# A change to a kernel

A Trainium2 kernel in Tile. Each change is traced through the code before it is run; then its result is given, and at the end why.

## The inputs

From the reference program:

~~~python
D_MODEL = 1024
BATCH = 1
SEQ = 256
DEPTH = 1
HEAD_DIM = 64
N_SWA_HEADS = 8
N_SWA_KV = 2
WINDOW = 128
BLOCK = 128
N_DSA_HEADS = 4
N_IDX_HEADS = 4
IDX_DIM = 64
TOPK_MAX = 256
N_MEM_HEADS = 4
MEM_LEN = 256
N_BRANCH = 3
D_FF = 4 * D_MODEL
ROPE_THETA = 10000.0
EPS = 1e-6
SWA_WIDTH = N_SWA_HEADS * HEAD_DIM
SWA_KV_WIDTH = N_SWA_KV * HEAD_DIM
DSA_WIDTH = N_DSA_HEADS * HEAD_DIM
MEM_WIDTH = N_MEM_HEADS * HEAD_DIM
IN_SPLITS = (SWA_WIDTH, SWA_KV_WIDTH, SWA_KV_WIDTH,
             DSA_WIDTH, HEAD_DIM, HEAD_DIM,
             N_IDX_HEADS * IDX_DIM, IDX_DIM, N_IDX_HEADS,
             MEM_WIDTH, N_BRANCH * D_MODEL)
D_IN = sum(IN_SPLITS)
DEPTH_2 = 2
N_A_LAYERS = DEPTH_2 // 2
N_B_LAYERS = DEPTH_2 - N_A_LAYERS
DN_ALPHA = (2.0 * DEPTH_2) ** 0.25
DN_BETA = (8.0 * DEPTH_2) ** -0.25
LN_EPS = 1e-5
FFN_DIM = int(math.ceil(8 * D_MODEL / 3 / 256)) * 256
SGU_HIDDEN = 4 * D_MODEL
SGU_HALF = SGU_HIDDEN // 2
SGU_GROUPS = 8
SGU_CHUNK = 128
N_HEADS = 16
def setup_inputs(seed=0):
    out = dict(first_inputs(seed))
    for name, value in second_inputs(seed + 1).items():
        if name != "x":
            out[name + "_2"] = value
    return out
def setup_inputs(seed=0):
    import zlib
    import numpy as np
    out = dict(_drawn_inputs(seed))
    spreads = {}
    factors = {'g_mix': 3.291,
     'b_gate': 8.0,
     'sinks': 23.624,
     'g_mem': 8.0,
     'g_mlp': 3.131,
     'g_final': 2.758,
     'rel_table_2': 4.062,
     'sgu_ln_g_2': 8.0,
     'sgu_ln_b_2': 51.02,
     'sgu_b_s_2': 4.737,
     'cmp_b1_2': 22.891}
    for name, (base, spread) in spreads.items():
        noise = np.random.default_rng([zlib.crc32(name.encode()), seed]).standard_normal(out[name].shape)
        drawn = base * np.exp(spread * noise) if base else spread * noise
        out[name] = jnp.asarray(drawn.astype(out[name].dtype))
    for name, factor in factors.items():
        out[name] = (out[name] * factor).astype(out[name].dtype)
    return out
~~~

## The kernel

This version passes the check below. Parts that the changes do not touch are left out, as marked.

~~~python
import math
from contextlib import ExitStack
import numpy as np
import concourse.bass as bass
import concourse.tile as tile
from concourse import mybir
import concourse._compat as _compat
def _quiet(msg, *args, **kwargs):
    pass
_compat.warn_once_per_call_stack = _quiet
_compat.log.warn_once_per_call_stack = _quiet
try:
    bass.log.warn_once_per_call_stack = _quiet
except Exception:
    pass
F32 = mybir.dt.float32
F32R = mybir.dt.float32r
I32 = mybir.dt.int32
AF = mybir.ActivationFunctionType
OP = mybir.AluOpType
AX = mybir.AxisListType
S = 256
D = 1024
KT = 8
EPS = 1e-6
LN_EPS = 1e-5
ALPHA = float(np.float32(4.0 ** 0.25))
BIG = 1e30
REPL = -3e38
class Null:
    def __getattr__(self, n):
        return self
    def __call__(self, *a, **k):
        return self
    def __getitem__(self, i):
        return self
    def __enter__(self):
        return self
    def __exit__(self, *a):
        return False
def flat(t):
    return t.rearrange("p a b -> p (a b)")
def consts():
# ... lines 44 to 53 left out
    hot = np.zeros((128, 384))
# ... lines 55 to 69 left out
class Stream:
    def __init__(self, nc, raw, hi, lo, specs, ahead_dma, ahead_prep):
        self.nc, self.raw, self.hi, self.lo = nc, raw, hi, lo
        self.dry = specs is None
        self.specs = [] if self.dry else specs
        self.i = self.nd = self.np = 0
        self.ad, self.ap = ahead_dma, ahead_prep
        self.r, self.t = {}, {}
    def load(self):
        ap, a, b = self.specs[self.nd]
        r = self.raw.tile([128, a, b], F32, name="wr")
        self.nc.sync.dma_start(r, ap)
        self.r[self.nd] = r
        self.nd += 1
    def prep(self):
# ... lines 85 to 87 left out
        for i in range(2):
            v = r[:, i * a // 2:(i + 1) * a // 2]
            h = self.hi.tile([128, a // 2, b], F32R, name="wh")
            l = self.lo.tile([128, a // 2, b], F32R, name="wl")
# ... lines 92 to 96 left out
    def pump(self):
        if self.dry:
            return
        n = len(self.specs)
        while self.nd < min(n, self.i + self.ad):
            self.load()
        while self.np < min(n, self.i + self.ap):
            self.prep()
    def get(self, w, r0, nk, c0, c1, pump=True):
        if self.dry:
            ap = w[r0:r0 + nk * 128, c0:c1].rearrange("(k p) n -> p k n", p=128)
            self.specs.append((ap, nk, c1 - c0))
            return [(Null(), Null()), (Null(), Null())]
        self.i += 1
        if pump or self.np < self.i:
            self.pump()
        return self.t.pop(self.i - 1)
class Ker:
    def __init__(self, tc, nc, I, C, ccols, out, specs):
        self.tc, self.nc, self.I, self.C, self.cc, self.out, self.specs = tc, nc, I, C, ccols, out, specs
        self.dry = specs is None
    def pool(self, name, bufs=1, **k):
        return Null() if self.dry else self.tc.tile_pool(name=name, bufs=bufs, **k)
    def run(self, stop=None):
        self.stop = stop
        with ExitStack() as es:
            P = lambda n, b=1, **k: es.enter_context(self.pool(n, b, **k))
# ... lines 124 to 133 left out
    def bank(self, tag="u"):
        return self.ps.tile([128, 512], F32, name=tag, tag=tag)
    def big(self, shape, dt=F32):
        return self.bp.tile(shape, dt, name="big", tag="big")
    def med(self, shape, dt=F32):
        return self.mp.tile(shape, dt, name="med", tag="med")
    def t2(self, shape, dt=F32):
        return self.tp.tile(shape, dt, name="t2", tag="t2")
    def small(self, n=1, name="s"):
        return self.sm.tile([128, n], F32, name=f"{name}{n}", tag=f"{name}{n}")
    def new_xT(self):
        return self.big([128, KT, S], F32R), self.big([128, KT, S], F32R)
    def load_cst(self, n, pool):
        a, b = self.cc[n]
        self.c[n] = pool.tile([128, b - a], F32, name="c_" + n)
        self.nc.scalar.dma_start(self.c[n], self.C[:, a:b])
    def cst(self, n):
        return self.c[n]
    def col(self, n, k):
        g, r = self.vec[n]
        return self.vt[g][:, r + k:r + k + 1]
    def dump(self, name, rows):
        if self.stop == name:
            for t in range(2):
                self.nc.sync.dma_start(self.out[0, t * 128:(t + 1) * 128], rows(t))
            return True
    def const(self):
# ... lines 161 to 164 left out
        self.ident = self.cst("ident")
        self.vec, self.vt = {}, []
        for g, names in enumerate((("ln_g_2", "ln_b_2", "g_mix", "g_mem", "g_mlp", "g_final"),
# ... lines 168 to 179 left out
            t = self.cp.tile([128, 128], F32, name=f"vt{g}")
            nc.vector.tensor_copy(t[:, :r], ps[:, :r])
            self.vt.append(t)
    def mm3(self, out, lh, ll, rh, rl, start, stop, **k):
        mm = self.nc.tensor.matmul
        mm(out, lh, rh, start=start, stop=False, **k)
        mm(out, lh, rl, start=False, stop=False, **k)
        mm(out, ll, rh, start=False, stop=stop, **k)
    def up(self, w, xh, xl, ps):
        for f in range(2):
            o = ps[:, f * S:(f + 1) * S]
            fs = slice(f * 128, (f + 1) * 128)
            for k in range(KT):
                wh, wl = w[k // 4]
                self.mm3(o, wh[:, k % 4, fs], wl[:, k % 4, fs], xh[:, k], xl[:, k], k == 0, k == KT - 1)
    def row(self, ws, xh, xl, out, t):
        ts = slice(t * 128, (t + 1) * 128)
        k = 0
        nk = KT // len(ws)
        for wh, wl in ws:
            for i in range(nk):
                self.mm3(out, xh[:, k, ts], xl[:, k, ts], wh[:, i], wl[:, i], k == 0, k == KT - 1)
                k += 1
    def down(self, w, hh, hl, acc, t, first, last):
        ts = slice(t * 128, (t + 1) * 128)
        mm = self.nc.tensor.matmul
        for k, (wh, wl) in enumerate(w):
            st, en = first and k == 0, last and k == 1
            for a, b, s, e in ((hh, wh, st, False), (hh, wl, False, False), (hl, wh, False, en)):
                for n in range(2):
                    mm(acc[t][n], a[:, k, ts], b[:, 0, n * 512:(n + 1) * 512], start=s, stop=e)
    def down_last(self, ws, hs, acc, t):
        ts = slice(t * 128, (t + 1) * 128)
        for n, c0, c1 in ((0, 0, 512), (1, 0, 256), (1, 256, 512)):
            for i, (w, (hh, hl)) in enumerate(zip(ws, hs)):
                for k, (wh, wl) in enumerate(w):
                    ns = slice(n * 512 + c0, n * 512 + c1)
                    self.mm3(acc[t][n][:, c0:c1], hh[:, k, ts], hl[:, k, ts], wh[:, 0, ns], wl[:, 0, ns], False,
                             i == 1 and k == 1, skip_group_check=c0 > 0)
    def split(self, h, l, x):
        self.nc.scalar.copy(h, x)
        self.nc.vector.tensor_sub(l, x, h.bitcast(F32))
    def rsqrt(self, nh):
        nc = self.nc
        y, a = self.small(name="nwy"), self.small(name="nwa")
        nc.vector.tensor_scalar(y.bitcast(I32), nh.bitcast(I32), -0.5, 519526879.0, op0=OP.mult, op1=OP.add)
        for _ in range(3):
            nc.vector.tensor_scalar(a, y, y, nh, op0=OP.mult, op1=OP.mult)
            nc.vector.tensor_scalar(y, a, 1.5, y, op0=OP.add, op1=OP.mult)
        return y
    def rms_rows(self, x, n, part=None):
        nc = self.nc
        mv, nh = self.stats(x, D, part), self.small(name="nh")
        nc.vector.tensor_scalar(nh, mv[:, 0:1], mv[:, 0:1], mv[:, 1:2], op0=OP.mult, op1=OP.add)
        nc.vector.tensor_scalar(nh, nh, -0.5, -0.5 * EPS, op0=OP.mult, op1=OP.add)
        y = self.rsqrt(nh)
        for h in range(2):
            hs = slice(h * 512, (h + 1) * 512)
            nc.vector.tensor_scalar(n[:, hs], x[:, hs], y, None, op0=OP.mult)
    def stats(self, x, width, part=None):
        nc = self.nc
        cuts = [0, 512, 768, 1024] if width == D else list(range(0, width + 1, 512))
        m = len(cuts) - 1
        st, mv = self.small(m * 6, "bst"), self.small(2, "bmv")
        for i, (c0, c1) in enumerate(zip(cuts, cuts[1:])):
            if part:
                part(c0, c1)
            nc.vector.bn_stats(st[:, 6 * i:6 * i + 6], x[:, c0:c1])
        nc.vector.bn_aggr(mv, st)
        return mv
    def ln_rows(self, x, width, part=None):
        nc = self.nc
        mv, nh = self.stats(x, width, part), self.small(name="nh")
        nc.vector.tensor_scalar(nh, mv[:, 1:2], -0.5, -0.5 * LN_EPS, op0=OP.mult, op1=OP.add)
        y = self.rsqrt(nh)
        for c in range(0, width, 512):
            nc.vector.tensor_scalar(x[:, c:c + 512], x[:, c:c + 512], mv[:, 0:1], y, op0=OP.subtract, op1=OP.mult)
# ... lines 257 to 259 left out
        ts = slice(t * 128, (t + 1) * 128)
# ... lines 261 to 296 left out
    def accs(self):
        return [[self.bank("acc") for _ in range(2)] for _ in range(2)]
    def ff(self, x, ups, act, wd, acc, hooks={}):
        nc, W = self.nc, self.W
# ... lines 301 to 303 left out
        c1 = 256 * m
        def dn(c, pump=True):
            return W.get(wd, c * 256, 2, 0, D, pump)
        nk = KT // m
        ws = [W.get(ups[0], 0, nk, 0, c1)]
# ... lines 309 to 352 left out
        ws = [dn(n - 2), dn(n - 1)]
# ... lines 354 to 357 left out
    def relu2(self, p, _, rows):
        nc = self.nc
        r = self.t2([128, 512], F32)
        y = self.t2([128, 512], F32)
        nc.scalar.activation(r, p, AF.Relu)
        nc.vector.tensor_mul(y, r, r)
        return y
    def swiglu(self, p, p3, rows):
        nc = self.nc
        n = 256 if rows else 512
        r = self.t2([128, 512], F32)
        y = self.t2([128, 512], F32)
        nc.scalar.activation(r[:, :n], p, AF.Silu)
        nc.vector.tensor_mul(y[:, :n], p3, r[:, :n])
        return y[:, :n]
    def hl(self):
        return (self.t2([128, 2, S], F32R), self.t2([128, 2, S], F32R))
    def rope_tables(self, p):
        nc, I = self.nc, self.I
        pos = p.tile([128, 2], I32, name="pos")
        nc.scalar.dma_start(pos, I["positions"].rearrange("o (t p) -> p (o t)", p=128))
        posf = p.tile([128, 2], F32, name="posf")
        nc.vector.tensor_copy(posf, pos)
        r = p.tile([128, 2, 32], F32, name="ang")
        q = p.tile([128, 2, 32], F32, name="angq")
# ... lines 383 to 394 left out
        cosT = p.tile([128, 2, 64], F32, name="cosT")
        sinT = p.tile([128, 2, 64], F32, name="sinT")
# ... lines 397 to 402 left out
        return cosT, sinT
    def rope(self, P, c0, nh, out, tmp, o0=0, paired=False):
        nc = self.nc
        n = nh * 64
        for t in range(2):
# ... lines 408 to 422 left out
            nc.vector.tensor_add(out[:, t, o0:o0 + n], out[:, t, o0:o0 + n], tmp[:, t, o0:o0 + n])
    def pair_T(self, src, dst, scale=1.0):
        ps = self.bank()
        for t in range(2):
            self.nc.tensor.transpose(ps[:, t * 128:(t + 1) * 128], src(t), self.ident)
        self.nc.scalar.activation(dst, ps[:, :S], AF.Copy, scale=scale)
    def rms_T(self, x, t, g, xT):
        n = self.med([128, D])
        self.rms_rows(x, n)
        self.norm_T(n, t, lambda k: self.col(g, k), None, xT)
    def heads(self, H, nk, score, mask, init, nm, den, vop):
        nc = self.nc
        nb = nk // 128
        G = min(H, 8 // nb)
        po = self.bank("acc")
        for h0 in range(0, H, G):
            PT = self.med([128, 8, 128])
            for h in range(h0, h0 + G):
# ... lines 441 to 447 left out
                else:
                    src = self.t2([128, 256], F32)[:, :nk]
                    nc.vector.tensor_tensor_reduce(src, ps[:, :nk], mask(h), 1.0, init(h), op0=OP.add, op1=OP.min,
                                                   accum_out=m)
                nc.scalar.activation(e[:, :nk], src, AF.Exp, bias=m, scale=-1.0, accum_out=den[:, h:h + 1])
                for b in range(nb):
                    i = (h - h0) * nb + b
                    if i % 4 == 0:
                        pt = self.bank("acc")
                    nc.tensor.transpose(pt[:, (i % 4) * 128:(i % 4 + 1) * 128], e[:, b * 128:(b + 1) * 128],
                                        self.ident)
                    if i % 4 == 3:
                        dst = flat(PT[:, i - 3:i + 1])
                        if (i // 4) % 2:
                            nc.vector.tensor_copy(dst, pt)
                        else:
                            nc.scalar.copy(dst, pt)
            for h in range(h0, h0 + G):
                for b in range(nb):
                    nc.tensor.matmul(po[:, h * 64:(h + 1) * 64], PT[:, (h - h0) * nb + b], vop(h, b),
                                     start=b == 0, stop=b == nb - 1)
        return po
    def attention(self, units, score_bank, pts):
        nc = self.nc
        groups = []
        for u in units:
            nb = u[0] // 128
            if groups and groups[-1][0][0] == u[0] and len(groups[-1]) * nb < 4:
                groups[-1].append(u)
            else:
                groups.append([u])
        es, PTs = {}, {}
        def front(i):
            e = es[i] = self.t2([128, 512])
            for j, (nk, score, mask, init, nm, den, v, out, done) in enumerate(groups[i]):
                ps = score_bank()
                score(ps[:, :nk])
                ej = e[:, j * nk:(j + 1) * nk]
                if mask is None:
                    nc.vector.tensor_reduce(nm, ps[:, :nk], axis=AX.X, op=OP.min)
                    src = ps[:, :nk]
                else:
                    nc.vector.tensor_tensor_reduce(ej, ps[:, :nk], mask, 1.0, init, op0=OP.add, op1=OP.min,
                                                   accum_out=nm)
                    src = ej
                nc.scalar.activation(ej, src, AF.Exp, bias=nm, scale=-1.0, accum_out=den)
        def middle(i):
            e, pt = es.pop(i), pts[i % 2]
            n = len(groups[i]) * groups[i][0][0]
            for c in range(0, n, 128):
                nc.tensor.transpose(pt[:, c:c + 128], e[:, c:c + 128], self.ident)
            PT = PTs[i] = self.t2([128, 512])
            if i % 3 == 0:
                nc.vector.tensor_copy(PT[:, :n], pt[:, :n])
            else:
                nc.scalar.copy(PT[:, :n], pt[:, :n])
        def back(i):
            PT = PTs.pop(i)
            c = 0
            for nk, score, mask, init, nm, den, v, out, done in groups[i]:
                nb = nk // 128
                for b in range(nb):
                    nc.tensor.matmul(out, PT[:, c:c + 128], v(b), start=b == 0, stop=b == nb - 1)
                    c += 128
                if done:
                    done()
        n = len(groups)
        for i in range(n + 3):
            if i < n:
                front(i)
            if 0 <= i - 2 < n:
                middle(i - 2)
            if 0 <= i - 3 < n:
                back(i - 3)
    def scale_heads(self, out, po, f, H):
        v = lambda a: a.rearrange("p (h d) -> p h d", d=64)
        self.nc.vector.tensor_mul(v(out), v(po), f[:, :, None].to_broadcast([128, H, 64]))
    def rows_T(self, rows, t, nt, oh, ol, step=1, tag="acc"):
        nc = self.nc
        ts = slice(t * 128, (t + 1) * 128)
        for j0 in range(0, nt, 4):
            m = min(4, nt - j0)
            ps = self.bank(tag)
            for j in range(m):
                nc.tensor.transpose(ps[:, j * 128:(j + 1) * 128], rows[:, (j0 + j) * 128:(j0 + j + 1) * 128], self.ident)
            v = ps.rearrange("p (j s) -> p j s", s=128)[:, :m, ::step]
            o = oh[:, j0:j0 + m, ts]
            nc.scalar.copy(o, v)
            nc.vector.tensor_sub(ol[:, j0:j0 + m, ts], v, o.bitcast(F32))
    def proj_out(self, wd, h, acc, hooks={}):
        W = self.W
        n = wd.shape[0] // 256
        dn = lambda c: W.get(wd, c * 256, 2, 0, D)
        hs = h(0)
        for c in range(n - 2):
            w = dn(c)
            nxt = h(c + 1)
            for t in range(2):
                self.down(w, *hs, acc, t, c == 0, False)
            hs = nxt
        hs = [hs, h(n - 1)]
        ws = [dn(n - 2), dn(n - 1)]
        for t in range(2):
            yield
            self.down_last(ws, hs, acc, t)
        yield
# ... lines 554 to 567 left out
    def rms_bound(self, R, acc, g, name, last):
        nc = self.nc
        X = self.big([128, 2, D])
# ... lines 571 to 573 left out
        def A(t):
            def part(c0, c1):
                nc.vector.tensor_add(X[:, t, c0:c1], acc[t][c0 // 512][:, c0 % 512:(c1 - 1) % 512 + 1], R[:, t, c0:c1])
            n[t] = self.med([128, D])
            self.rms_rows(X[:, t], n[t], part)
        def B(t):
            self.norm_T(n[t], t, lambda k: self.col(g, k), None, xT)
        def C(t):
            if last:
                nc.vector.scalar_tensor_tensor(X[:, t], n[t], ALPHA, gB, op0=OP.mult, op1=OP.mult)
        return A, B, C, X, xT
    def bcast(self, row, name):
        t = self.gp.tile([128, row.shape[1]], F32, name=name)
        self.nc.scalar.dma_start(t, row.to_broadcast([128, row.shape[1]]))
        return t
    def ln_bound(self, R, acc, layer, i, scale, last=False):
# ... lines 590 to 593 left out
        X = None if last else self.big([128, 2, D])
# ... lines 595 to 598 left out
        def A(t):
            r[t] = self.med([128, D])
            def part(c0, c1):
                nc.vector.scalar_tensor_tensor(r[t][:, c0:c1], acc[t][c0 // 512][:, c0 % 512:(c1 - 1) % 512 + 1], scale,
                                               R[:, t, c0:c1], op0=OP.mult, op1=OP.add)
            self.ln_rows(r[t], D, part)
        def B(t):
            if last:
                nc.vector.tensor_mul(r[t], r[t], gB)
                nc.vector.tensor_add(r[t], r[t], bB)
                nc.sync.dma_start(self.out[0, t * 128:(t + 1) * 128], r[t])
                return
            self.norm_T(r[t], t, lambda k: self.col("ln_g_2", o + k), lambda k: self.col("ln_b_2", o + k), xT)
        def C(t):
            if last:
                return
            nc.vector.scalar_tensor_tensor(X[:, t], r[t], ALPHA, gB, op0=OP.mult, op1=OP.mult)
            nc.vector.tensor_add(X[:, t], X[:, t], bB)
        return A, B, C, X, xT
    def ffn(self, x, layer, i, acc, hooks={}):
        I = self.I
        return self.ff(x, [I["ffn_w1_2"][layer, i], I["ffn_w3_2"][layer, i]], self.swiglu, I["ffn_w2_2"][layer, i],
                       acc, hooks)
    def chain(self, R, mgh, mgl):
        I = self.I
        acc = self.accs()
        s = self.proj_out(I["w_out"][0], lambda c: (mgh[:, 2 * c:2 * c + 2], mgl[:, 2 * c:2 * c + 2]), acc)
        next(s)
        def step(s, bound, make):
            A, B, C, X, x = bound
            acc = self.accs() if make else None
            nxt = make(x, acc) if make else None
            self.weave(s, A, B, C, nxt)
            return nxt, X, x, acc
        s, X, x, acc = step(s, self.rms_bound(R, acc, "g_mlp", "x1", False), lambda x, acc: self.ff(
            x, [I["w_mlp_in"][0]], self.relu2, I["w_mlp_out"][0], acc))
        if self.dump("x1", lambda t: X[:, t]):
            return
        s, X, x, acc = step(s, self.rms_bound(X, acc, "g_final", "b1", True), lambda x, acc: self.ffn(x, 0, 0, acc))
        if self.dump("ab1", lambda t: X[:, t]):
            return
        s, X, x, acc = step(s, self.ln_bound(X, acc, 0, 0, 0.5), lambda x, acc: self.sgu(x, acc))
        if self.dump("ah0", lambda t: X[:, t]):
            return
        s, X, x, acc = step(s, self.ln_bound(X, acc, 0, 1, 1.0), lambda x, acc: self.ffn(x, 0, 1, acc))
        if self.dump("ah1", lambda t: X[:, t]):
            return
        s, X, x, acc = step(s, self.ln_bound(X, acc, 0, 2, 0.5), lambda x, acc: self.kv_ffn(x, acc))
        if self.dump("ah2", lambda t: X[:, t]):
            return
        s, X, x, acc = step(s, self.ln_bound(X, acc, 1, 0, 0.5), lambda x, acc: self.nsa(x, acc))
        if self.dump("ah3", lambda t: X[:, t]):
            return
        s, X, x, acc = step(s, self.ln_bound(X, acc, 1, 1, 1.0), lambda x, acc: self.ffn(x, 1, 1, acc))
# ... lines 653 to 655 left out
    def sgu(self, x, acc):
        nc, I, W = self.nc, self.I, self.W
        w_in = I["sgu_w_in_2"][0]
        H = 2048
        wT = self.med([128, 8, 128])
        ws = self.med([128, 8, 128])
# ... lines 662 to 671 left out
        def vrow(ws, j, t):
            ps = self.bank()
            self.row(ws, *x, ps, t)
            nc.scalar.activation(v[t][:, j * 512:(j + 1) * 512], ps, AF.Gelu)
        def vw(j):
            c = H + j * 512
            return W.get(w_in, 0, 4, c, c + 512) + W.get(w_in, 512, 4, c, c + 512)
        ws = W.get(w_in, 0, 4, H, H + 512)
        yield
        ws = ws + W.get(w_in, 512, 4, H, H + 512, False)
# ... lines 682 to 703 left out
        def mixed(c):
            ps = self.bank()
            for f in range(2):
                for t in range(2):
                    o = f * S + t * 128
                    nc.tensor.matmul(ps[:, o:o + 128], v[t][:, (2 * c + f) * 128:(2 * c + f + 1) * 128], wT[:, c],
                                     start=True, stop=True)
            y = self.t2([128, 512], F32)
            nc.vector.tensor_add(y.rearrange("p (n t) -> p n t", n=4), ps.rearrange("p (n t) -> p n t", n=4),
                                 bs[:, c:c + 1].to_broadcast([128, 4, 128]))
            nc.vector.tensor_mul(y, y, flat(u[c // 4][:, 2 * (c % 4):2 * (c % 4) + 2]))
            h, l = self.hl()
            self.split(flat(h), flat(l), y)
            return h, l
        yield from self.proj_out(I["sgu_w_out_2"][0], mixed, acc)
    def toeplitz(self):
        nc, I = self.nc, self.I
        rel = self.p2.tile([32, 16], F32, name="rel")
        nc.scalar.dma_start(rel, I["rel_table_2"])
        self.load_cst("hot", self.p2)
        ps = self.bank()
        nc.tensor.matmul(ps[:16, :384], rel, self.cst("hot")[:32], start=True, stop=True)
        f = self.med([16, 384])
        nc.vector.memset(f[:, 256:], BIG)
        nc.vector.tensor_scalar(f[:, :256], ps[:16, :256], -1.0, None, op0=OP.mult)
        scr = self.dp.tile([16, 384], F32, name="scr")
        nc.scalar.dma_start(scr, f)
        out = []
        for i in range(2):
            tp = self.big([128, 8, 256])
            if not self.dry:
                src = bass.AP(tensor=scr.tensor, offset=scr.offset + i * 8 * 384, ap=[[1, 128], [384, 8], [1, 256]])
                nc.scalar.dma_start(tp, src)
            out.append(tp)
        return out
    def kv_ffn(self, x, acc):
        nc, I, W = self.nc, self.I, self.W
# ... lines 741 to 743 left out
        kvs = [kvc, self.kv[:, 0], self.kv[:, 1]]
        def row(ws, j, t):
            ps = self.bank()
            self.row(ws, *x, ps, t)
            nc.scalar.copy(kvs[j][:, t], ps)
        def ld(j):
            return W.get(kvw, 0, 4, j * 512, (j + 1) * 512) + W.get(kvw, 512, 4, j * 512, (j + 1) * 512)
        ws = W.get(kvw, 0, 4, 0, 512)
        yield
        ws = ws + W.get(kvw, 512, 4, 0, 512, False)
# ... lines 754 to 761 left out
        self.kT = self.big([128, 2, 4, S])
        def heads_T(slot, put):
            d = self.med([128, 2, 4, 2, 64])
            for t in range(2):
                src = kvs[slot // 2][:, t, slot % 2 * 256:(slot % 2 + 1) * 256].rearrange("p (g d) -> p g d", g=4)
                nc.vector.tensor_copy(d[:, t], src[:, :, None, :].to_broadcast([128, 4, 2, 64]))
            for a in range(2):
                ps = self.bank()
                for g in range(2):
                    for t in range(2):
                        nc.tensor.transpose(ps[:, g * S + t * 128:g * S + (t + 1) * 128],
                                            d[:, t, 2 * a + g].rearrange("p a b -> p (a b)"), self.ident)
                put(a, ps.rearrange("p (g s) -> p g s", g=2))
        for slot in (2, 4):
            heads_T(slot, lambda a, ps: nc.scalar.copy(self.kT[:, slot // 2 - 1, 2 * a:2 * a + 2], ps))
        pe = self.p2.tile([128, 2, 16], F32, name="pe")
        per = self.med([32, 128])
        nc.scalar.dma_start(per, I["cmp_pe_2"].rearrange("s (j a) d -> (s j) (a d)", a=2))
        ps = self.bank()
        nc.tensor.transpose(ps[:, :32], per, self.ident[:32, :32])
        nc.vector.tensor_copy(flat(pe), ps[:, :32])
        self.w2 = self.p2.tile([128, 2, 2, 64], F32, name="w2")
        self.w2d = self.p2.tile([128, 2, 2, 64], F32, name="w2d")
# ... lines 785 to 789 left out
        for slot in range(2):
            T = self.med([128, 4, S])
            def put(a, ps):
                gs = slice(2 * a, 2 * a + 2)
                nc.scalar.copy(T[:64, gs], ps[:64])
                nc.vector.tensor_copy(T[64:, gs, :S - 1], ps[64:, :, 1:])
# ... lines 796 to 805 left out
        def compress():
            hid = []
            for s in range(2):
                w1 = I["cmp_w1_2"][s]
                ws = W.get(w1, 0, 8, 0, 256) + W.get(w1, 1024, 8, 0, 256)
                ps = self.bank()
                fh, fo = fl[0][:, s], fl[1][:, s]
                for f in range(2):
                    k = 0
                    for wh, wl in ws:
                        for i in range(4):
                            fs = slice(f * 128, (f + 1) * 128)
                            self.mm3(ps[:, f * 60:(f + 1) * 60], wh[:, i, fs], wl[:, i, fs], fh[:, k], fo[:, k],
                                     k == 0, k == 15)
                            k += 1
                h = self.p2.tile([128, 2, 60], F32, name=f"hid{s}")
                for f in range(2):
                    nc.scalar.activation(h[:, f], ps[:, f * 60:(f + 1) * 60], AF.Gelu, bias=self.col("cmp_b1_2", 2 * s + f))
                hid.append(h)
            self.kcT = self.p2.tile([128, 60], F32, name="kcT")
            ps = self.bank()
            for f in range(2):
                nc.tensor.matmul(ps[:, :60], self.w2d[:, f].rearrange("p a b -> p (a b)"), hid[0][:, f],
                                 start=f == 0, stop=f == 1)
            nc.vector.tensor_copy(self.kcT, ps[:, :60])
            hr = self.med([128, 2, 4, 4, 32])
            nc.vector.memset(hr, 0.0)
            for f in range(2):
                for r in range(4):
                    nc.vector.tensor_copy(hr[:, f, :, r, :15], hid[1][:, f].rearrange("p (g n) -> p g n", g=4))
            self.vc = self.p2.tile([128, 4, 4, 64], F32, name="vc")
            nc.vector.memset(self.vc, 0.0)
            ps = self.bank()
            for g in range(4):
                for f in range(2):
                    nc.tensor.matmul(ps[:, g * 64:(g + 1) * 64], hr[:, f, g].rearrange("p a b -> p (a b)"),
                                     self.w2[:, 1, f], start=f == 0, stop=f == 1)
            for r in range(4):
                rs = slice(32 * r, 32 * r + 32)
                nc.vector.tensor_copy(self.vc[rs, :, r], ps[rs, :256].rearrange("p (g d) -> p g d", g=4))
        f = self.ffn(x, 1, 0, acc, {2: compress})
        for _ in range(3):
            next(f)
        yield from f
    def nsa(self, x, acc):
        nc, I, W = self.nc, self.I, self.W
        wq = I["nsa_w_qg_2"][0]
        qT = self.big([128, KT, S])
        tp = self.toeplitz()
        ws = W.get(wq, 0, 4, 0, 512)
        yield
        ws = ws + W.get(wq, 512, 4, 0, 512, False)
        rows = []
        for t in range(2):
            ps = self.bank()
            self.row(ws, *x, ps, t)
            r = self.t2([128, 512], F32)
            nc.scalar.copy(r, ps)
            rows.append(r)
            yield
        W.pump()
        def put(f, ps):
            nc.scalar.activation(flat(qT[:, f:f + 2]).rearrange("p (a s) -> p a s", s=128),
                                 ps.rearrange("p (a s) -> p a s", s=128)[:, :, ::-1], AF.Copy, scale=-0.125)
        for c in range(2, 4):
            ws = W.get(wq, 0, KT, c * 256, (c + 1) * 256)
            ps = self.bank()
            self.up(ws, *x, ps)
            put(2 * c, ps)
        for c in range(2):
            ps = self.bank()
            for f in range(2):
                for t in range(2):
                    o = f * S + t * 128
                    nc.tensor.transpose(ps[:, o:o + 128], rows[t][:, (2 * c + f) * 128:(2 * c + f + 1) * 128], self.ident)
            put(2 * c, ps)
        ws = W.get(wq, 0, KT, 1024, 1072)
        gn = self.p2.tile([128, 2, 48], F32, name="gn")
        ga = self.p2.tile([128, 2, 48], F32, name="ga")
        for t in range(2):
            ps = self.bank()
            self.row(ws, *x, ps[:, :48], t)
            nc.scalar.activation(gn[:, t], ps[:, :48], AF.Exp, scale=-1.0)
            ps = self.bank()
            nc.tensor.matmul(ps[:, :48], self.cst("anti"), gn[:, t], start=True, stop=True)
            nc.vector.tensor_copy(ga[:, t], ps[:, :48])
        nc.vector.tensor_scalar(ga, ga, 1.0, None, op0=OP.add)
        nc.vector.reciprocal(ga, ga)
        oh, ol = self.big([128, KT, S], F32R), self.big([128, KT, S], F32R)
        hb = lambda h: slice(64 * (h % 2), 64 * (h % 2) + 64)
        ec = self.p2.tile([128, 16, 32], F32, name="ec")
        nc.vector.memset(ec, 0.0)
        for t in range(2):
            ts = slice(t * 128, (t + 1) * 128)
            nk = (t + 1) * 128
            nn = 15 if t else 7
            c0 = 31 if t else 159
            gt = ga[:, t].rearrange("p (h b) -> p h b", b=3)
            orow = self.med([128, D])
            sc = self.t2([128, 16, 15], F32)
            for e in range(2):
                ps = self.bank()
                for j in range(8):
                    nc.tensor.matmul(ps[:, j * 16:j * 16 + nn], qT[64 * e:64 * e + 64, j, ts],
                                     self.kcT[64 * e:64 * e + 64, (j // 2) * 15:(j // 2) * 15 + nn], start=True, stop=True)
                v = ps[:, :128].rearrange("p (h n) -> p h n", n=16)
                for i in range(2):
                    nc.vector.tensor_add(sc[:, 8 * i + e:8 * i + e + 7:2, :nn], v[:, 4 * i:4 * i + 4, :nn],
                                         tp[i][:, e::2, c0:c0 + 16 * (nn - 1) + 1:16])
            nm, den = self.small(16, "nmc"), self.small(16, "denc")
            nc.vector.tensor_reduce(nm, sc[:, :, :nn], axis=AX.X, op=OP.min)
            nc.vector.tensor_sub(sc[:, :, :nn], sc[:, :, :nn], nm[:, :, None].to_broadcast([128, 16, nn]))
            nc.scalar.activation(ec[:, :, :nn], sc[:, :, :nn], AF.Exp, scale=-1.0)
            nc.vector.tensor_reduce(den, ec[:, :, :nn], axis=AX.X, op=OP.add)
            nc.vector.reciprocal(den, den)
            if t == 0:
                nc.vector.tensor_scalar(den, den, self.cst("rowok"), None, op0=OP.mult)
            nc.vector.tensor_mul(den, den, gt[:, :, 0])
            pt = self.bank()
            for g in range(4):
                nc.tensor.transpose(pt[:, g * 128:(g + 1) * 128], ec[:, 4 * g:4 * g + 4].rearrange("p a b -> p (a b)"), self.ident)
            pc = self.t2([128, 4, 128], F32)
            nc.vector.tensor_copy(flat(pc), pt)
            for i in range(2):
                po = self.bank()
                for g in range(2):
                    nc.tensor.matmul(po[:, g * S:(g + 1) * S], pc[:, 2 * i + g],
                                     self.vc[:, 2 * i + g].rearrange("p a b -> p (a b)"), start=True, stop=True)
                self.scale_heads(orow[:, i * 512:(i + 1) * 512], po, den[:, 8 * i:8 * i + 8], 8)
            units = []
            for b in range(2):
                for i in range(2):
                    nm, den = self.small(8, "nm"), self.small(8, "den")
                    po = acc[i][0]
                    def done(b=b, i=i, den=den, po=po):
                        rc = self.small(8, "rc")
                        nc.vector.reciprocal(rc, den)
                        nc.vector.tensor_mul(rc, rc, gt[:, 8 * i:8 * i + 8, 1 + b])
                        tmp = self.t2([128, 512], F32)
                        self.scale_heads(tmp, po, rc, 8)
                        os_ = orow[:, i * 512:(i + 1) * 512]
                        nc.vector.tensor_add(os_, os_, tmp)
                    for h in range(8):
                        hh = 8 * i + h
                        units.append((
                            nk, lambda o, hh=hh, b=b: nc.tensor.matmul(
                                o, qT[hb(hh), hh // 2, ts], self.kT[hb(hh), b, hh // 4, :nk], start=True, stop=True),
                            tp[i][:, h, 256 - nk:], BIG, nm[:, h:h + 1], den[:, h:h + 1],
                            lambda kb, hh=hh, b=b: self.kv[:, b, kb, 256 + (hh // 4) * 64:320 + (hh // 4) * 64],
                            po[:, h * 64:(h + 1) * 64], done if h == 7 else None))
            self.attention(units, self.bank, (acc[0][1], acc[1][1]))
            self.rows_T(orow, t, KT, oh, ol, -1, "u")
        yield from self.proj_out(I["nsa_w_o_2"][0], lambda c: (oh[:, 2 * c:2 * c + 2], ol[:, 2 * c:2 * c + 2]), acc)
    def mixers(self, p):
        nc, I, W = self.nc, self.I, self.W
        w_in, wm = I["w_in"][0], I["w_mem_kv"][0]
        R = self.big([128, 2, D])
# ... lines 963 to 968 left out
        sink = p.tile([128, 8], F32, name="sink")
        nc.scalar.dma_start(sink, I["sinks"].to_broadcast([128, 8]))
        nsink = p.tile([128, 8], F32, name="nsink")
        nc.vector.tensor_scalar(nsink, sink, -1.0, None, op0=OP.mult)
        x = self.new_xT()
        for t in range(2):
            self.rms_T(R[:, t], t, "g_mix", x)
        self.cosT, self.sinT = self.rope_tables(p)
        def rowproj(w, c0, c1, x, P):
            if c1 - c0 > 256:
                ws = W.get(w, 0, 4, c0, c1) + W.get(w, 512, 4, c0, c1)
            else:
                ws = W.get(w, 0, KT, c0, c1)
            for t in range(2):
                ps = self.bank()
                self.row(ws, *x, ps[:, :c1 - c0], t)
                if t:
                    nc.scalar.copy(P[:, t], ps[:, :c1 - c0])
                else:
                    nc.vector.tensor_copy(P[:, t], ps[:, :c1 - c0])
# ... lines 989 to 1004 left out
        PI = self.med([128, 2, 452])
# ... lines 1006 to 1008 left out
        vd = p.tile([128, 2, 64], F32, name="vd")
        nc.vector.tensor_copy(vd, PI[:, :, 64:128])
        qiT = p.tile([128, 2, S], F32, name="qiT")
        kiT = p.tile([128, S], F32, name="kiT")
        for j in range(2):
            self.pair_T(lambda t: Ri[:, t, j * 128:(j + 1) * 128], qiT[:, j])
        dup = p.tile([128, 2, 2, 64], F32, name="kidup")
        nc.vector.tensor_copy(dup, Ri[:, :, None, 256:320].to_broadcast([128, 2, 2, 64]))
        self.pair_T(lambda t: flat(dup[:, t]), kiT)
        wi = p.tile([128, 2, 4], F32, name="wi")
        nc.vector.tensor_scalar(wi, PI[:, :, 448:452], 1.0 / 16, None, op0=OP.mult)
        isc = p.tile([128, 384], F32, name="isc")
        madd = p.tile([128, 384], F32, name="madd")
        TK = [(0, 0, 128), (1, 128, 256)]
        for t, o, nk in TK:
# ... lines 1024 to 1043 left out
        kd = p.tile([128, 2, 64], F32, name="kd")
        self.rope(PI, 0, 1, kd, self.med([128, 2, 64]))
        dup2 = p.tile([128, 2, 2, 64], F32, name="kddup")
        nc.vector.tensor_copy(dup2, kd[:, :, None, :].to_broadcast([128, 2, 2, 64]))
        kdT = p.tile([128, S], F32, name="kdT")
        self.pair_T(lambda t: flat(dup2[:, t]), kdT)
        PM = self.med([128, 2, 512])
# ... lines 1051 to 1053 left out
        ksT = p.tile([128, S], F32, name="ksT")
        self.pair_T(lambda t: Rk[:, t], ksT)
        vs = p.tile([128, 2, 128], F32, name="vs")
# ... lines 1057 to 1059 left out
        qdT = p.tile([128, 2, S], F32, name="qdT")
        for j in range(2):
            self.pair_T(lambda t: Rd[:, t, j * 128:(j + 1) * 128], qdT[:, j], -0.125)
        PQ = self.med([128, 2, 512])
# ... lines 1064 to 1072 left out
        mkT = p.tile([128, 2, S], F32, name="mkT")
        qmT = p.tile([128, 2, S], F32, name="qmT")
        mv = p.tile([128, 2, S], F32, name="mv")
        w = W.get(wm, 0, KT, 0, 256)
        ps = self.bank()
# ... lines 1078 to 1081 left out
        ps = self.bank()
        self.up(w, *x, ps)
        nc.scalar.activation(flat(qmT), ps, AF.Copy, scale=-0.125)
# ... lines 1085 to 1092 left out
                def score(h, out):
                    q, k = qk(h, t)
                    nc.tensor.matmul(out, q, k[:, :nk], start=True, stop=True)
# ... lines 1096 to 1151 left out
_INS = ['x', 'mem', 'positions', 'g_mix', 'w_in', 'b_gate', 'sinks', 'g_mem', 'w_mem_kv', 'w_proj_swa', 'w_proj_dsa',
# ... lines 1153 to 1155 left out
def program(nc, arrays, stop=None):
    aps = {}
    for name, a in arrays.items():
        aps[name] = nc.dram_tensor(f"in_{name}_dram", a.shape, mybir.dt.from_np(a.dtype), kind="ExternalInput").ap()
    out = nc.dram_tensor("out_0_dram", (1, S, D), F32, kind="ExternalOutput").ap()
    _, cols = consts()
    C = aps.pop("consts")
    specs = Ker(Null(), Null(), aps, C, cols, out, None).run(stop)
    with tile.TileContext(nc) as tc:
        Ker(tc, nc, aps, C, cols, out, specs).run(stop)
def kernel(**inputs):
    import concourse.bacc as bacc
    from concourse.bass_utils import run_bass_kernel_spmd
    arrays = {n: np.ascontiguousarray(inputs[n]) for n in _INS}
    arrays["consts"] = consts()[0]
    nc = bacc.Bacc("TRN2", target_bir_lowering=False, num_devices=1)
    program(nc, arrays)
    r = run_bass_kernel_spmd(nc, [{f"in_{n}_dram": a for n, a in arrays.items()}], core_ids=[0])
    return r.results[0]["out_0_dram"]
~~~

## The check

Each version is built for the chip and then run in the instruction-level simulator with its race detector on. The run must end, and the outputs must be finite and agree with the reference within bounds. A version can fail by a data race, a semaphore race, a deadlock, NaN or inf, wrong values, a read of memory that it has not written, or a refusal by the build. The simulator fills memory that was never written with NaN and refuses most reads of bytes that still belong to an earlier tile. Tile gives a tile its slot at its first write; tiles of one tag take their slots in the order in which the code first writes them, while other ready work may be reordered; a deadlock over slots is found when the kernel is built.

## Change 1, to the kernel above

~~~diff
--- before.py
+++ after.py
@@ -467,7 +467,7 @@
                     nc.tensor.matmul(po[:, h * 64:(h + 1) * 64], PT[:, (h - h0) * nb + b], vop(h, b),
                                      start=b == 0, stop=b == nb - 1)
         return po
-    def attention(self, units, score_bank, pts):
+    def attention(self, units, score_bank, pts, side=iter(())):
         nc = self.nc
         groups = []
         for u in units:
@@ -519,6 +519,9 @@
                 middle(i - 2)
             if 0 <= i - 3 < n:
                 back(i - 3)
+            next(side, None)
+        for _ in side:
+            pass
     def scale_heads(self, out, po, f, H):
         v = lambda a: a.rearrange("p (h d) -> p h d", d=64)
         self.nc.vector.tensor_mul(v(out), v(po), f[:, :, None].to_broadcast([128, H, 64]))
@@ -720,9 +723,10 @@
         nc, I = self.nc, self.I
         rel = self.p2.tile([32, 16], F32, name="rel")
         nc.scalar.dma_start(rel, I["rel_table_2"])
-        self.load_cst("hot", self.p2)
+        hot = self.med([128, 384])
+        nc.scalar.dma_start(hot, self.C[:, self.cc["hot"][0]:self.cc["hot"][1]])
         ps = self.bank()
-        nc.tensor.matmul(ps[:16, :384], rel, self.cst("hot")[:32], start=True, stop=True)
+        nc.tensor.matmul(ps[:16, :384], rel, hot[:32], start=True, stop=True)
         f = self.med([16, 384])
         nc.vector.memset(f[:, 256:], BIG)
         nc.vector.tensor_scalar(f[:, :256], ps[:16, :256], -1.0, None, op0=OP.mult)
@@ -822,12 +826,15 @@
                 for f in range(2):
                     nc.scalar.activation(h[:, f], ps[:, f * 60:(f + 1) * 60], AF.Gelu, bias=self.col("cmp_b1_2", 2 * s + f))
                 hid.append(h)
-            self.kcT = self.p2.tile([128, 60], F32, name="kcT")
+            self.kcB = self.p2.tile([128, 4, 2, 16], F32, name="kcB")
+            nc.vector.memset(self.kcB, 0.0)
             ps = self.bank()
             for f in range(2):
                 nc.tensor.matmul(ps[:, :60], self.w2d[:, f].rearrange("p a b -> p (a b)"), hid[0][:, f],
                                  start=f == 0, stop=f == 1)
-            nc.vector.tensor_copy(self.kcT, ps[:, :60])
+            for e in range(2):
+                hs = slice(64 * e, 64 * e + 64)
+                nc.vector.tensor_copy(self.kcB[hs, :, e, :15], ps[hs, :60].rearrange("p (g n) -> p g n", g=4))
             hr = self.med([128, 2, 4, 4, 32])
             nc.vector.memset(hr, 0.0)
             for f in range(2):
@@ -867,11 +874,17 @@
         def put(f, ps):
             nc.scalar.activation(flat(qT[:, f:f + 2]).rearrange("p (a s) -> p a s", s=128),
                                  ps.rearrange("p (a s) -> p a s", s=128)[:, :, ::-1], AF.Copy, scale=-0.125)
-        for c in range(2, 4):
-            ws = W.get(wq, 0, KT, c * 256, (c + 1) * 256)
-            ps = self.bank()
-            self.up(ws, *x, ps)
-            put(2 * c, ps)
+        ws = W.get(wq, 0, KT, 1024, 1072)
+        gn = self.p2.tile([128, 2, 48], F32, name="gn")
+        ga = self.p2.tile([128, 2, 48], F32, name="ga")
+        for t in range(2):
+            ps = self.bank()
+            self.row(ws, *x, ps[:, :48], t)
+            nc.scalar.activation(gn[:, t], ps[:, :48], AF.Exp, scale=-1.0)
+        ps = self.bank()
+        nc.tensor.matmul(ps[:, :96], self.cst("anti"), flat(gn), start=True, stop=True)
+        nc.vector.tensor_scalar(flat(ga), ps[:, :96], 1.0, None, op0=OP.add)
+        nc.vector.reciprocal(ga, ga)
         for c in range(2):
             ps = self.bank()
             for f in range(2):
@@ -879,82 +892,90 @@
                     o = f * S + t * 128
                     nc.tensor.transpose(ps[:, o:o + 128], rows[t][:, (2 * c + f) * 128:(2 * c + f + 1) * 128], self.ident)
             put(2 * c, ps)
-        ws = W.get(wq, 0, KT, 1024, 1072)
-        gn = self.p2.tile([128, 2, 48], F32, name="gn")
-        ga = self.p2.tile([128, 2, 48], F32, name="ga")
-        for t in range(2):
-            ps = self.bank()
-            self.row(ws, *x, ps[:, :48], t)
-            nc.scalar.activation(gn[:, t], ps[:, :48], AF.Exp, scale=-1.0)
-            ps = self.bank()
-            nc.tensor.matmul(ps[:, :48], self.cst("anti"), gn[:, t], start=True, stop=True)
-            nc.vector.tensor_copy(ga[:, t], ps[:, :48])
-        nc.vector.tensor_scalar(ga, ga, 1.0, None, op0=OP.add)
-        nc.vector.reciprocal(ga, ga)
+        for c in range(2, 4):
+            ws = W.get(wq, 0, KT, c * 256, (c + 1) * 256)
+            ps = self.bank()
+            self.up(ws, *x, ps)
+            put(2 * c, ps)
         oh, ol = self.big([128, KT, S], F32R), self.big([128, KT, S], F32R)
         hb = lambda h: slice(64 * (h % 2), 64 * (h % 2) + 64)
-        ec = self.p2.tile([128, 16, 32], F32, name="ec")
-        nc.vector.memset(ec, 0.0)
-        for t in range(2):
-            ts = slice(t * 128, (t + 1) * 128)
-            nk = (t + 1) * 128
+        gt = [ga[:, t].rearrange("p (h b) -> p h b", b=3) for t in range(2)]
+        co = [self.med([128, D]) for _ in range(2)]
+        ec = [self.p2.tile([128, 16, 32], F32, name=f"ec{t}") for t in range(2)]
+        for t in range(2):
+            nc.vector.memset(ec[t], 0.0)
+        def compressed(t):
             nn = 15 if t else 7
             c0 = 31 if t else 159
-            gt = ga[:, t].rearrange("p (h b) -> p h b", b=3)
-            orow = self.med([128, D])
-            sc = self.t2([128, 16, 15], F32)
-            for e in range(2):
-                ps = self.bank()
-                for j in range(8):
-                    nc.tensor.matmul(ps[:, j * 16:j * 16 + nn], qT[64 * e:64 * e + 64, j, ts],
-                                     self.kcT[64 * e:64 * e + 64, (j // 2) * 15:(j // 2) * 15 + nn], start=True, stop=True)
-                v = ps[:, :128].rearrange("p (h n) -> p h n", n=16)
-                for i in range(2):
-                    nc.vector.tensor_add(sc[:, 8 * i + e:8 * i + e + 7:2, :nn], v[:, 4 * i:4 * i + 4, :nn],
-                                         tp[i][:, e::2, c0:c0 + 16 * (nn - 1) + 1:16])
+            e = ec[t][:, :, :nn]
+            ps = self.bank()
+            for j in range(8):
+                nc.tensor.matmul(ps[:, j * 32:(j + 1) * 32], qT[:, j, t * 128:(t + 1) * 128], flat(self.kcB[:, j // 2]),
+                                 start=True, stop=True)
+            yield
+            v = ps[:, :256].rearrange("p (h n) -> p h n", n=16)
+            for i in range(2):
+                nc.vector.tensor_add(e[:, 8 * i:8 * i + 8], v[:, 8 * i:8 * i + 8, :nn],
+                                     tp[i][:, :, c0:c0 + 16 * (nn - 1) + 1:16])
             nm, den = self.small(16, "nmc"), self.small(16, "denc")
-            nc.vector.tensor_reduce(nm, sc[:, :, :nn], axis=AX.X, op=OP.min)
-            nc.vector.tensor_sub(sc[:, :, :nn], sc[:, :, :nn], nm[:, :, None].to_broadcast([128, 16, nn]))
-            nc.scalar.activation(ec[:, :, :nn], sc[:, :, :nn], AF.Exp, scale=-1.0)
-            nc.vector.tensor_reduce(den, ec[:, :, :nn], axis=AX.X, op=OP.add)
+            nc.vector.tensor_reduce(nm, e, axis=AX.X, op=OP.min)
+            nc.vector.tensor_sub(e, e, nm[:, :, None].to_broadcast([128, 16, nn]))
+            nc.scalar.activation(e, e, AF.Exp, scale=-1.0)
+            yield
+            nc.vector.tensor_reduce(den, e, axis=AX.X, op=OP.add)
             nc.vector.reciprocal(den, den)
             if t == 0:
                 nc.vector.tensor_scalar(den, den, self.cst("rowok"), None, op0=OP.mult)
-            nc.vector.tensor_mul(den, den, gt[:, :, 0])
+            nc.vector.tensor_mul(den, den, gt[t][:, :, 0])
+            yield
             pt = self.bank()
             for g in range(4):
-                nc.tensor.transpose(pt[:, g * 128:(g + 1) * 128], ec[:, 4 * g:4 * g + 4].rearrange("p a b -> p (a b)"), self.ident)
+                nc.tensor.transpose(pt[:, g * 128:(g + 1) * 128], flat(ec[t][:, 4 * g:4 * g + 4]), self.ident)
             pc = self.t2([128, 4, 128], F32)
             nc.vector.tensor_copy(flat(pc), pt)
+            yield
             for i in range(2):
                 po = self.bank()
                 for g in range(2):
-                    nc.tensor.matmul(po[:, g * S:(g + 1) * S], pc[:, 2 * i + g],
-                                     self.vc[:, 2 * i + g].rearrange("p a b -> p (a b)"), start=True, stop=True)
-                self.scale_heads(orow[:, i * 512:(i + 1) * 512], po, den[:, 8 * i:8 * i + 8], 8)
-            units = []
+                    nc.tensor.matmul(po[:, g * S:(g + 1) * S], pc[:, 2 * i + g], flat(self.vc[:, 2 * i + g]),
+                                     start=True, stop=True)
+                self.scale_heads(co[t][:, i * 512:(i + 1) * 512], po, den[:, 8 * i:8 * i + 8], 8)
+                yield
+        def side():
+            for _ in zip(compressed(0), compressed(1)):
+                yield
+        units = []
+        for t in range(2):
+            ts = slice(t * 128, (t + 1) * 128)
+            nk = (t + 1) * 128
+            orow = self.med([128, D])
             for b in range(2):
                 for i in range(2):
                     nm, den = self.small(8, "nm"), self.small(8, "den")
                     po = acc[i][0]
-                    def done(b=b, i=i, den=den, po=po):
+                    def done(t=t, b=b, i=i, den=den, po=po, orow=orow):
                         rc = self.small(8, "rc")
                         nc.vector.reciprocal(rc, den)
-                        nc.vector.tensor_mul(rc, rc, gt[:, 8 * i:8 * i + 8, 1 + b])
-                        tmp = self.t2([128, 512], F32)
-                        self.scale_heads(tmp, po, rc, 8)
+                        nc.vector.tensor_mul(rc, rc, gt[t][:, 8 * i:8 * i + 8, 1 + b])
                         os_ = orow[:, i * 512:(i + 1) * 512]
-                        nc.vector.tensor_add(os_, os_, tmp)
+                        if b == 0:
+                            self.scale_heads(os_, po, rc, 8)
+                        else:
+                            tmp = self.t2([128, 512], F32)
+                            nc.vector.tensor_add(os_, os_, co[t][:, i * 512:(i + 1) * 512])
+                            self.scale_heads(tmp, po, rc, 8)
+                            nc.vector.tensor_add(os_, os_, tmp)
+                        if b and i:
+                            self.rows_T(orow, t, KT, oh, ol, -1, "u")
                     for h in range(8):
                         hh = 8 * i + h
                         units.append((
-                            nk, lambda o, hh=hh, b=b: nc.tensor.matmul(
+                            nk, lambda o, hh=hh, b=b, ts=ts, nk=nk: nc.tensor.matmul(
                                 o, qT[hb(hh), hh // 2, ts], self.kT[hb(hh), b, hh // 4, :nk], start=True, stop=True),
                             tp[i][:, h, 256 - nk:], BIG, nm[:, h:h + 1], den[:, h:h + 1],
                             lambda kb, hh=hh, b=b: self.kv[:, b, kb, 256 + (hh // 4) * 64:320 + (hh // 4) * 64],
                             po[:, h * 64:(h + 1) * 64], done if h == 7 else None))
-            self.attention(units, self.bank, (acc[0][1], acc[1][1]))
-            self.rows_T(orow, t, KT, oh, ol, -1, "u")
+        self.attention(units, self.bank, (acc[0][1], acc[1][1]), side())
         yield from self.proj_out(I["nsa_w_o_2"][0], lambda c: (oh[:, 2 * c:2 * c + 2], ol[:, 2 * c:2 * c + 2]), acc)
     def mixers(self, p):
         nc, I, W = self.nc, self.I, self.W
~~~

### Trace

1. The diff, hunk by hunk.
   - `attention` gains `side`, advanced once per trip and drained after the loop.
   - `toeplitz` moves `hot` from pool `p2` to tag `med`, loaded by a scalar-queue DMA.
   - `compress` replaces `kcT` [128,60] with `kcB` [128,4,2,16], zeroed and then filled by halves.
   - `nsa` moves the gates ahead of the query projections of `for c in range(2, 4)`. One `anti` matmul covers 96 columns, and the add of 1 is fused.
   - The compressed branch becomes generator `compressed(t)`, with `ec0` and `ec1` in `p2`, `co` (two `med` tiles) and one `u` bank for all 16 heads.
   - The units of both `t` form one list. `done` now closes over `t` and `orow`, adds `co`, and calls `rows_T`.

2. `hot`: who writes it before the matmul? `nc.scalar.dma_start(hot, self.C[:, ...])` fills 128x384, the shape of `hot = np.zeros((128, 384))`, and the matmul reads `hot[:32]`. The DMA and matmul are tracked through the tile. At 1536 bytes it fits a tag whose tiles reach 4096. Its last reader is that matmul, so the slot comes back without any help from `f`. In the dry run `self.C` and `self.cc` are real objects. This closes.

3. `kcB`: are any bytes unwritten? `memset(self.kcB, 0.0)` covers everything. Then for e=0 partitions 0–63, and for e=1 partitions 64–127, `kcB[hs, :, e, :15]` takes `ps[hs, :60]` viewed as 4x15. The source and destination start on the same partition. The operation is a single-input VectorE read of PSUM, which the Trainium skill allows on its PSUM page. Remaining entries stay zero, column 15 included.

4. Block-diagonal score matmul: `qT[:, j, ts]` gives K=128, M=128; `flat(kcB[:, j//2])` is [128,32]; the output is columns 32j to 32j+31.
   - j=0: columns 0–14 use the upper-half query, head 0, and columns 16–30 use partitions 64–127, head 1.
   - j=3: heads 6 and 7, group 1. j=7: heads 14 and 15, group 3, columns 224–255.
   - The view `h n` with n=16 therefore indexes head 2j+e, matching `hb(hh)` and `hh // 2`.
   - The opposite halves multiply zeros against finite queries, so sums are unchanged.

5. Does the repeated start in one bank damage a sum? Each of the eight matmuls is a complete group with start and stop both true. The Trainium skill's PSUM page says that the first-matmul flag clears bits, not data, in the bank; no later matmul accumulates onto earlier columns. The values remain.

6. Bias indices: for t=1, nn=15, c0=31, the last index is 31+16*14=255. For t=0, nn=7, c0=159, the last is 159+96=255. The old `sc[8i+e::2]` with `tp[i][:, e::2]` pairs head 8i+h with plane h, and so does the new slice. One operand is PSUM and one SBUF.

7. Working in place in `ec[t]`: could junk reach the transposes? The memset zeroes all 32 columns, and add, reduce, subtract and Exp touch only `:nn`. Columns nn to 31 stay zero, so the products with `vc` beyond nn vanish. Masked rows of t=0 give a difference of zero and a denominator of nn, then `rowok` is applied. No NaN arises here.

8. Gates: `flat(gn)` is [128,96]; both halves are written by the two Exp trips before the matmul. `anti` reverses partitions for each column independently, so joining both `t` gives what two matmuls gave. Adding 1 while leaving PSUM, then taking the reciprocal, is the same formula. The weight stream is re-recorded by the dry run of the same code, so `specs` follow the new order. `rows` remain live until the later transposes, as before.

9. Side timing: each `compressed` has six yields: scores, Exp, denominator, transpose, and one after each output half. Does `zip` cut off the second generator? On its seventh call it stops at generator 0; generator 1 has only its empty tail left. Nothing is skipped.

10. Attention trips: t=0 makes 32/4=8 groups, t=1 makes 32/2=16, n=24, 27 trips.
    - Trip 0: front(0), then both score matmuls of the side.
    - Trip 4: `back(1)` calls `done(t=0,b=0,i=0)`, first writing `orow`; then the side writes half 0 of both `co`.
    - Trip 5: half 1 of both `co`.
    - Trip 8: `back(5)` is the first `done` with b=1 and reads `co[0]` half 0, already written.
    - Trip 10: `back(7)` ends t=0 with `rows_T`, after both halves of `orow` are complete.
    - Trip 26: `back(23)` ends t=1. `proj_out` follows.
    The change from nk 128 to 256 begins a new group because `groups[-1][0][0] == u[0]` fails.

11. Late binding: scores bind `hh, b, ts, nk`; values bind `hh, b`; `done` binds `t, b, i, den, po, orow`; `tp`, `nm` and `out` are evaluated at append. `gt` and `co` are lists indexed by bound `t`. No stale loop variable remains.

12. `po` reuse: `acc[i][0]` is written by the next (b, i) after `done` read it, in code order, and Tile orders that pair and same-bank accesses by two engines. The `pt` banks alternate likewise. No unordered pair appears.

13. `med` slots: could `co` and `orow` deadlock? First writes run orow0, co0, co1, then orow1 after trip 10. orow0 and co0 have their last reads in code before orow1's first write, so three are live at once. The pool size is in left-out lines of `run`. Even where co1 had to wait for orow0, the t=0 units need neither co1 nor its result, so they could advance while enough `u` banks remained.

14. `t2` slots: by trip 4, e2, e3, PT1, pc0, pc1 and e4 give six. With fewer, `middle(2)` transposes and `back(1)` need no new `t2` slot and release e2 and PT1. `u`: two side score banks are held across front(1), whose own banks are each released by the reduction beside them. `denc16` and `nmc16` now need two instances; the size of that pool is left out.

15. Space: `p2` loses 1536 and 240 bytes and gains 2048 for the second `ec` plus 512, about +0.8 KiB. The total cannot be formed from the printed lines, and the growth is small.

16. Weighing: arithmetic, indices, initialisation and closures all close. What remains is pool depth or space in unseen lines. The riskiest new access is `co[t]` read in `done`; it closes because `scale_heads(co[t]...)` runs at trips 4 and 5 and the first read is at trip 8. The forecast is a pass.

Verdict before the run: it passes the check (chance of passing: 80 in 100).

### Result

The version passed the check.

## Why change 1 passed

A near version read memory that it had not written, or went out of bounds:

~~~text
RuntimeError: Attempt to read data for sbuf tensor med_12384 (id: 1614) accessed memory that's potentially conflicting with
  - med_9886 (line 139, 
~~~

From that version to this one:

~~~diff
--- before.py
+++ after.py
@@ -943,6 +943,5 @@
                 yield
         def side():
-            for a, b in zip(compressed(0), compressed(1)):
-                yield
+            for _ in zip(compressed(0), compressed(1)):
                 yield
         units = []
~~~

The version holds because the side work reaches `co[t]` before `done` reads it. In code order, `back(5)` at trip 8 is the first b=1 `done` for t=0, and it reads `co[t][:, i * 512:(i + 1) * 512]` for i=0. `back(7)` at trip 10 reads the other half. `for _ in zip(compressed(0), compressed(1)):` with one `yield` advances one stage per trip, so `scale_heads(co[t]...)` runs at trips 4 and 5.

The near version had two `yield` lines in that loop body. Each stage then took two trips: half 0 was written at trip 8 and half 1 at trip 10. `next(side, None)` stands after `back(i - 3)`, so both reads would precede their writes. The closing `for _ in side:` comes too late for this.

Its message reports a read of a `med` tile whose bytes conflict with another `med` tile. The tile read is likely `co[0]`; the message gives only tile numbers. The rule, that most reads of bytes that still belong to an earlier tile are refused, comes from the check and the message. What such a read would return on a chip is not run.

The trace in hindsight. The forecast was right, and step 10 decided it, with step 9's count of six yields: `co` is written at trips 4 and 5 and first read at trip 8. Recounted, 8 plus 16 groups give n=24 and 27 trips, with `back(1)`, `back(5)`, `back(7)` and `back(23)` at trips 4, 8, 10 and 26. Step 15's growth is 2560 minus 1776, or 784 bytes, before padding.

One point of step 14 is false: `nmc16` does not need two instances, because within one stage `tensor_sub` reads the first `nm` for the last time before the second generator's `tensor_reduce` writes its own; only the two `denc16` tiles are live together, from the denominators at trip 2 to the last `scale_heads` at trip 5. The other steps hold.

Steps 13, 14 and 15 left pool depths and the space total open, because those lines are left out; the pass settles that this version builds and ends. It does not show whether the waits imagined there with fewer slots ever occur.

To carry over. When side work is stepped by a generator inside a pipelined loop, count its yields per trip and check that each tile it writes comes, in code order, before the main loop's first read of it, including where `next` stands within the trip.
